# A change to a kernel

A Trainium2 kernel in raw Bass. Each change is traced through the code before it is run; then its result is given, and at the end why.

## The inputs

From the reference program:

~~~python
D_MODEL = 1024
BATCH = 1
SEQ = 1024
DEPTH = 1
CHUNK = 64
WINDOW = 128
WIN_CHUNKS = WINDOW // CHUNK
A_HEADS = 8
A_KV_HEADS = 2
A_HEAD_DIM = 64
A_GROUP = A_HEADS // A_KV_HEADS
B_HEADS = 8
B_Q_RANK = 256
B_KV_RANK = 128
B_NOPE_DIM = 64
B_ROPE_DIM = 32
B_V_DIM = 64
B_QK_DIM = B_NOPE_DIM + B_ROPE_DIM
ROPE_THETA = 10000.0
Q_BLOCK = 128
D_FF = 4 * D_MODEL
N_BRANCH = 2
EPS = 1e-6
A_Q_COLS = A_HEADS * A_HEAD_DIM
A_KV_COLS = A_KV_HEADS * A_HEAD_DIM
GATE_COLS = N_BRANCH * D_MODEL
COL_SIZES = [A_Q_COLS, A_KV_COLS, A_KV_COLS, B_Q_RANK, B_KV_RANK, B_ROPE_DIM, GATE_COLS]
COL_SPLITS = [int(v) for v in np.cumsum(COL_SIZES)[:-1]]
IN_COLS = int(sum(COL_SIZES))
A_OUT = A_HEADS * A_HEAD_DIM
B_OUT = B_HEADS * B_V_DIM
kernel_name = "hybrid_swa_sink_mla_gated_block"
_drawn_inputs = setup_inputs
def setup_inputs(seed: int = 0) -> dict:
    key = jax.random.key(seed)
    ks = jax.random.split(key, 24)
    f32 = jnp.float32
    def nrm(k, shape, scale):
        return jax.random.normal(k, shape, f32) * scale
    def gain(k, dim):
        return 1.0 + 0.02 * jax.random.normal(k, (DEPTH, dim), f32)
    offs = jax.random.randint(ks[1], (BATCH, 1), 0, 64, dtype=jnp.int32) * CHUNK
    positions = (offs + jnp.arange(SEQ, dtype=jnp.int32)[None, :]).astype(jnp.int32)
    return {
        "x": nrm(ks[0], (BATCH, SEQ, D_MODEL), 1.0),
        "positions": positions,
        "g_mix": gain(ks[2], D_MODEL),
        "w_in": nrm(ks[3], (DEPTH, D_MODEL, IN_COLS), D_MODEL ** -0.5),
        "b_gate": nrm(ks[4], (DEPTH, GATE_COLS), 0.1),
        "g_qa": gain(ks[5], A_HEAD_DIM),
        "g_ka": gain(ks[6], A_HEAD_DIM),
        "sinks_a": nrm(ks[7], (DEPTH, A_HEADS), 0.5),
        "g_cq": gain(ks[8], B_Q_RANK),
        "g_ckv": gain(ks[9], B_KV_RANK),
        "w_uq": nrm(ks[10], (DEPTH, B_Q_RANK, B_HEADS * B_QK_DIM), B_Q_RANK ** -0.5),
        "w_ukv": nrm(ks[11], (DEPTH, B_KV_RANK, B_HEADS * (B_NOPE_DIM + B_V_DIM)), B_KV_RANK ** -0.5),
        "g_qb": gain(ks[12], B_QK_DIM),
        "g_kb": gain(ks[13], B_QK_DIM),
        "w_branch_a": nrm(ks[14], (DEPTH, A_OUT, D_MODEL), A_OUT ** -0.5),
        "w_branch_b": nrm(ks[15], (DEPTH, B_OUT, D_MODEL), B_OUT ** -0.5),
        "w_out": nrm(ks[16], (DEPTH, D_MODEL, D_MODEL), D_MODEL ** -0.5),
        "g_mlp": gain(ks[17], D_MODEL),
        "w_ff1": nrm(ks[18], (DEPTH, D_MODEL, D_FF), D_MODEL ** -0.5),
        "w_ff2": nrm(ks[19], (DEPTH, D_FF, D_MODEL), D_FF ** -0.5),
    }
def setup_inputs(seed=0):
    import zlib
    import numpy as np
    out = dict(_drawn_inputs(seed))
    spreads = {}
    factors = {'g_mix': 8.0,
     'b_gate': 8.0,
     'g_qa': 8.0,
     'g_ka': 8.0,
     'sinks_a': 8.0,
     'g_cq': 8.0,
     'g_ckv': 8.0,
     'g_qb': 8.0,
     'g_kb': 8.0,
     'g_mlp': 9.264}
    for name, (base, spread) in spreads.items():
        noise = np.random.default_rng([zlib.crc32(name.encode()), seed]).standard_normal(out[name].shape)
        drawn = base * np.exp(spread * noise) if base else spread * noise
        out[name] = __import__('jax').numpy.asarray(drawn.astype(out[name].dtype))
    for name, factor in factors.items():
        out[name] = (out[name] * factor).astype(out[name].dtype)
    return out
~~~

## The kernel

This version passes the check below. Parts that the changes do not touch are left out, as marked.

~~~python
from contextlib import ExitStack
import numpy as np
import concourse.bass as bass
from concourse import mybir
F32 = mybir.dt.float32
F32R = mybir.dt.float32r
I32 = mybir.dt.int32
ACT = mybir.ActivationFunctionType
ALU = mybir.AluOpType
AX = mybir.AxisListType
P = 128
S = 1024
D = 1024
T = S // P
KD = D // P
HALF = S // 2
# ... lines 17 to 21 left out
B_HEADS, NOPE, ROPE, V_DIM = 8, 64, 32, 64
QK = NOPE + ROPE
RH = ROPE // 2
B_GROUP = 2
B_GROUPS = B_HEADS // B_GROUP
# ... lines 27 to 33 left out
ZC = max(w for _, w in CHUNKS)
# ... lines 35 to 41 left out
LAST = PAIRS - 1
MASKED = 1e30
N_A = 2 * T
Q_BLOCK = 4
# ... lines 46 to 52 stand in the diff
PT_RING = 4
SC_RING = 3
# ... lines 55 to 60 stand in the diff
SHIFTS = {57: (0, 1), 58: (2, 3), 60: (4, 5), 61: (6, 7), 62: (8, 9), 63: (10, 11)}
SECOND = {60: (0,), 61: (1,), 62: (2,), 63: (3,)}
SLOPES = [float(2.0 ** (-8.0 * (h + 1) / A_HEADS)) for h in range(A_HEADS)]
INV_FREQ = (np.float32(10000.0) ** (-np.arange(RH, dtype=np.float32) / np.float32(RH))).tolist()
# ... lines 65 to 70 left out
def build(nc, x, positions, g_mix, w_in, b_gate, g_qa, g_ka, sinks_a, g_cq, g_ckv,
# ... lines 72 to 76 left out
    with ExitStack() as ctx:
        def sem(name):
            return ctx.enter_context(nc.semaphore(name))
        def const(name, shape, dt=F32):
            return ctx.enter_context(nc.sbuf_tensor(name, shape, dt))
        ident = const("ident", [P, P])
# ... lines 83 to 130 left out
        def place(name, kib, shape, dt=F32):
            pad = int(kib * 1024) - used
            with nc.sbuf_tensor("pad_" + name, [P, pad // 4], F32):
                with nc.sbuf_tensor(name, shape, dt) as t_:
                    return t_
        hT_hi = place("hT_hi", 8, [P, KD, S], F32R)
        hT_lo = place("hT_lo", 40, [P, KD, S], F32R)
# ... lines 138 to 150 left out
        gate = [place(f"gate{i}", 88 + 4 * i, [P, S]) for i in range(2)]
        g_raw = [place(f"g_raw{i}", 153 + 4 * i, [P, KD, P]) for i in range(2)]
        k_dup = place("k_dup", 161, [P, T, A_KV, 2, A_DIM])
        rope_tmp = [place(f"rope_tmp{i}", 166 + 0.5 * i, [P, T, RH]) for i in range(6)]
        qaT = place("qaT", 96, [P, 4, S])
        kaT = place("kaT", 112, [P, A_KV, CHUNK + S])
# ... lines 157 to 160 left out
        cqT = place("cqT", 140.75, [P, 2, S])
        ckvT = place("ckvT", 148.75, [P, S])
        pos_row_i = place("pos_row_i", 140.75, [P, S], I32)
        pos_row = place("pos_row", 144.75, [P, CHUNK + S])
        yTa = place("yTa", 161, [P, 4, S])
        w_at = [189, 191.5]
# ... lines 167 to 174 stand in the diff
        qT_hi = [place(f"qT_hi{i}", kq_at[i], [P, S], F32R) for i in range(KQ_RING)]
        qT_lo = [place(f"qT_lo{i}", kq_at[i] + 4, [P, S], F32R) for i in range(KQ_RING)]
# ... lines 177 to 189 stand in the diff
        gate_b = place("gate_b", 40, [P, KD, S])
        mT_hi = place("mT_hi", 8, [P, KD, S], F32R)
        mT_lo = place("mT_lo", 40, [P, KD, S], F32R)
        raw = [place(f"raw{i}", 153 + 4 * i, [P, 1024]) for i in range(2)]
# ... lines 194 to 201 left out
        w2_hi = [place(f"w2_hi{b}", 72 + 4 * b, [P, HALF], F32R) for b in range(7)]
        w2_lo = [place(f"w2_lo{b}", 74 + 4 * b, [P, HALF], F32R) for b in range(7)]
        u_hi = [place(f"u_hi{b}", 100 + 4 * b, [P, HALF], F32R) for b in range(7)]
        u_lo = [place(f"u_lo{b}", 102 + 4 * b, [P, HALF], F32R) for b in range(7)]
        w1_raw = [place(f"w1_raw{i}", 140 + 8 * i, [P, KD, P]) for i in range(2)]
        w2_raw = [place(f"w2_raw{b}", 74 + 4 * b, [P, HALF]) for b in range(7)]
        u_raw = [place(f"u_raw{b}", 102 + 4 * b, [P, HALF]) for b in range(7)]
        sum1 = place("sum1", 128, [P, 4, HALF])
        sum6 = place("sum6", 153, [P, 4, HALF])
        sum7 = place("sum7", 193, [P, 4, HALF])
        relu_t = place("relu_t", 201, [P, HALF])
        r11 = place("r11", 203, [P, HALF])
        r12 = place("r12", 205, [P, HALF])
        gate_d = nc.dram_tensor("gate_store", (2 * KD, P, S), F32, kind="Internal").ap()
        r_d = nc.dram_tensor("r_store", (2, 2, P, Q_BLOCK), F32, kind="Internal").ap()
        PS = ctx.enter_context(nc.psum_tensor("PS", [P, 8, 512], F32))
# ... lines 218 to 245 left out
        bw_landed = [sem(f"bw_landed{i}") for i in range(BW_RING)]
# ... lines 247 to 278 left out
        approx_read = sem("approx_read")
        nmax_ready = sem("nmax_ready")
        nmax_landed = [sem(f"nmax_landed{i}") for i in range(2)]
        st_done = sem("st_done")
# ... lines 283 to 288 stand in the diff
        y_added = sem("y_added")
        sum_landed = sem("sum_landed")
        rsum_b_ready = sem("rsum_b_ready")
        r_stored = sem("r_stored")
# ... lines 293 to 364 left out
        def wait_small_read(eng, n):
            if n in A_BY_ACT:
                eng.wait_ge(aT_act_ready, A_BY_ACT.index(n) + 1)
            else:
                eng.wait_ge(aT_dve_ready, A_BY_DVE.index(n) + 1)
# ... lines 370 to 381 left out
        def peeled(eng, n, body):
            body(0, True)
            with eng.Fori(1, n) as i:
# ... lines 385 to 398 left out
        def slot(t):
            h, r = t // HEAD_SLOTS, t % HEAD_SLOTS
            half, kt = (0, r) if r < Q_BLOCK else (1, r - Q_BLOCK)
            return h, half, kt, P * max(0, kt - Q_BLOCK * half)
        def diagonal(t):
            return (t // Q_BLOCK) % 3 != 1
        def p_tile(t):
# ... lines 406 to 411 stand in the diff
            return slice(half * HALF + c, (half + 1) * HALF)
        def prep_bank(g, p):
            return 7 if p % 2 else 4
        APPROX = {1: 0, 2: 1, 4: 2, 5: 3, 7: 4, 8: 5, 10: 6, 11: 7}
        CHUNKS_OF = tuple((n, c) for n in range(T) for c in range(0, (n + 1) * P, HALF))
        N_CHUNKS = len(CHUNKS_OF)
        def chunk(a):
            n, c = CHUNKS_OF[a % N_CHUNKS]
            return a // N_CHUNKS, n, c, min(HALF, (n + 1) * P - c)
# ... lines 421 to 439 stand in the diff
        def small_bank(n):
            return SMALL_BANKS[n % 4]
        def small_at(p):
# ... lines 443 to 459 left out
        def preparations(t):
            h, r = t // HEAD_SLOTS, t % HEAD_SLOTS
# ... lines 462 to 468 left out
        AT = {p: b for b, p in enumerate(PRODUCTS)}
# ... lines 470 to 486 left out
        def wait_used(eng, i, p):
            if i:
                eng.wait_ge(down_done, BLOCKS7 * (i - 1) + 4 * AT[p] + 4)
# ... lines 490 to 503 left out
        def _(sp):
# ... lines 505 to 547 left out
            def group_load(g):
# ... lines 549 to 551 left out
                sp.dma_start(wukv[s][:, :], w_ukv_d[:, g * B_GROUP * P:(g + 1) * B_GROUP * P]).then_inc(wb_landed[s], 16)
# ... lines 553 to 566 left out
            def nmax_move(h, *tiles):
                with nc.allow_non_contiguous_dma(reason="128 numbers from a column to a row"):
                    for n in tiles:
                        half, i = n // Q_BLOCK, n % Q_BLOCK
                        if half == 0:
                            sp.wait_ge(approx_read, N_CHUNKS * h + i + 1)
                        else:
                            sp.wait_ge(nmax_ready, Q_BLOCK * h + i + 1)
                        sp.dma_start(qT_hi[h % KQ_RING][QK:QK + 1, n * P:(n + 1) * P].bitcast(F32), b_nmax[:, half, i:i + 1]
                                     ).then_inc(nmax_landed[half], 16)
# ... lines 577 to 582 left out
            def sum_move(h):
                sp.wait_ge(s_read, h + 1)
                if h:
                    sp.wait_ge(rsum_b_ready, h)
                for part in range(4):
                    sp.dma_start(b_sum[:, part, :], s_raw[32 * part:32 * part + 1, :].rearrange(
                        "o (p t) -> o p t", t=Q_BLOCK)).then_inc(sum_landed, 16)
            def reciprocal_store(h):
                sp.wait_ge(rsum_b_ready, h + 1)
                sp.dma_start(r_d[h % 2].rearrange("s p t -> p s t"), b_rsum[:, :, :]).then_inc(r_stored, 16)
            def reciprocal_spread(h):
                sp.wait_ge(r_stored, 16 * (h + 1))
                if h >= 2:
                    sp.wait_ge(y_normed, 2 * h - 2)
                for half in range(2):
                    sp.dma_start(r_row[half][head_rows(h), :],
                                 r_d[h % 2][half].rearrange("p t -> (p t)").rearrange("(o q) -> o q", o=1
                                                                                      ).partition_broadcast(V_DIM)
                                 ).then_inc(r_landed[half], 16)
            def branch_load(e):
                b, d = ORDER[e]
                if e >= BW_RING:
                    sp.wait_ge(bw_ready, e - BW_RING + 1)
                w = (w_branch_a, w_branch_b)[b][0]
                sp.dma_start(b_raw[e % BW_RING][:, :, :], w[:, d * P:(d + 1) * P].rearrange("(k p) n -> p k n", p=P)
                             ).then_inc(bw_landed[e % BW_RING], 16)
            def fetch_a(d):
                if d >= 4:
                    sp.wait_ge(gate_mul, ORDER.index((0, d - 4)) + 1)
                sp.dma_start(gate_a[:, d, :], gate_d[d]).then_inc(ga_landed[d % 4], 16)
            def fetch_b(d):
                if d >= 4:
                    sp.wait_ge(gate_mul, ORDER.index((1, d - 4)) + 1)
                sp.dma_start(gate_b[:, d, :], gate_d[KD + d]).then_inc(gb_landed[d % 4], 16)
            for h in range(B_HEADS):
                more = h + 1 < B_HEADS
                if h < 2:
                    sp.wait_ge(proj_done, T * (h + 1))
                    group_load(h + 2)
                if h == 5:
# ... lines 623 to 645 stand in the diff
            fetch_a(3)
            for e in range(BW_RING, 8):
                branch_load(e)
            sp.wait_ge(yB_ready, BLOCKS)
# ... lines 650 to 707 left out
        def _(pool):
            pool.memset(ident[:, :], 0.0).then_inc(ident_ready, 1)
# ... lines 710 to 736 left out
            pool.wait_ge(const_ready, 1 + RH)
# ... lines 738 to 783 left out
            def b_power(n):
# ... lines 785 to 787 left out
                power(b_rstd[:, ts, :], b_ms[:, ts, :], 4 * 2 * B_GROUP, (P, 4, 2 * B_GROUP)).then_inc(b_rstd_ready, 1)
# ... lines 789 to 800 left out
            def b_rotate(n):
# ... lines 802 to 805 left out
                pool.tensor_tensor(q, q, bcast(gr, [P, 4, B_GROUP, ROPE]), ALU.mult).then_inc(b_rotary, 1)
# ... lines 807 to 817 left out
                pool.tensor_tensor(q2, a2, a3, ALU.add).then_inc(b_normed, 1)
# ... lines 819 to 823 left out
            for p in range(4 * 2 * KD):
                k = a_step(p)
                if k is not None and 1 <= k <= N_A:
# ... lines 827 to 839 left out
            def yA_lanes(j):
                pool.tensor_scalar(yT_hi[j][:, :], yTa[:, j, :], 1.0, 1.0, ALU.mult, ALU.mult).then_inc(yA_hi_done, 1)
                pool.wait_ge(yA_hi_done, j + 1)
                pool.tensor_tensor(yT_lo[j][:, :], yTa[:, j, :], yT_hi[j][:, :], ALU.subtract).then_inc(yA_split, 1)
            def chain(n):
                b_power(n)
                b_scale(n)
                b_rotate(n)
            def add_step(h, step, out, a, b):
# ... lines 849 to 873 stand in the diff
                if e == 0:
                    pool.wait_ge(bT_done, T * B_GROUPS)
                if e >= BW_RING:
                    pool.wait_ge(branch_done, e - BW_RING + 1)
                split(b_raw[s][:, :, :], bw_hi[s][:, :, :], bw_lo[s][:, :, :], bw_hi_done, e + 1, bw_ready)
# ... lines 879 to 908 stand in the diff
                branch_splits(e)
            for k in range(8):
                pool.wait_ge(raw_landed[k % 2], 16 * (k // 2 + 1))
                if k == 0:
                    pool.wait_ge(st_done, N_SLOTS)
# ... lines 914 to 962 left out
            def fold(into, p, q):
                pool.tensor_tensor(acc(into)[:, q, :], acc(into)[:, q, :], acc(p)[:, q, :], ALU.add).then_inc(folded, 1)
# ... lines 965 to 999 left out
        def _(act):
# ... lines 1001 to 1007 left out
            def zw_high(n):
                act.wait_ge(zraw_landed[n], 16)
                w = CHUNKS[0][1]
                act.activation(zw_hi[0][:, 4 * n:4 * n + 4, 0:w], z_raw[n][:, :, 0:w], ACT.Copy).then_inc(zw_hi_done, 1)
# ... lines 1012 to 1017 left out
            def z_out(c, t):
# ... lines 1019 to 1021 left out
                if c0 == C_END:
                    act.activation(Zv[:, t, :], src[:, 0:V_COLS], ACT.Copy)
                    act.activation(Zr[:, t, 0:w - V_COLS], src[:, V_COLS:w], ACT.Copy).then_inc(z_evac, 1)
                else:
                    dst = Zq[:, t, c0:c0 + w] if c0 < C_END else Zr[:, t, c0 - C_END - V_COLS:c0 - C_END - V_COLS + w]
                    act.activation(dst, src, ACT.Copy).then_inc(z_evac, 1)
# ... lines 1028 to 1067 left out
            def small_read(n):
# ... lines 1069 to 1072 left out
                act.activation(dst, PS[:, small_bank(n), :], ACT.Copy, scale=gain).then_inc(aT_act_ready, 1)
# ... lines 1074 to 1084 left out
            act.activation(gw_hi[0][:, :, :], g_raw[0][:, :, :], ACT.Copy).then_inc(gw_hi_done, 1)
# ... lines 1086 to 1088 left out
            act.activation(v_even[0:CHUNK, 1:T, :], Zv[CHUNK:P, 0:T - 1, :], ACT.Copy).then_inc(v_even_ready, 1)
            act.activation(v_even[CHUNK:P, :, :], Zv[0:CHUNK, :, :], ACT.Copy).then_inc(v_even_ready, 1)
            def group_act(g, p):
                m = T * g + p
                if p < T:
# ... lines 1094 to 1099 left out
                    act.activation(sqB[:, :], PS[:, prep_bank(g, p), 0:B_GROUP * (QK + P)], ACT.Square).then_inc(proj_act_read, 1)
                else:
                    hh, what, h = (p - 8) // 4, (p // 2) % 2, (B_GROUP * g + p % 2) % KQ_RING
                    cols = slice(hh * HALF, (hh + 1) * HALF)
                    act.wait_ge(bT_done, 8 * g + p - 7)
                    if p == T and g >= 2:
                        act.wait_ge(st_done, HEAD_SLOTS * (2 * g - 2))
# ... lines 1107 to 1109 left out
                    else:
                        act.activation(kT_hi[h][0:QK, cols], PS[0:QK, prep_bank(g, p), :], ACT.Copy).then_inc(qk_hi_done, 1)
            def exps_a(k):
# ... lines 1113 to 1117 left out
                sc = scA[k % SC_RING]
                for g in range(A_GROUP):
                    ins = act.activation(sc[:, g, 0:WIN + 1], sc[:, g, 0:WIN + 1], ACT.Exp,
                                         bias=a_nmax[:, s, g:g + 1], accum_out=a_sum[:, ss, g:g + 1])
                ins.then_inc(exp_done, 1)
            def pt_out(k):
# ... lines 1124 to 1126 left out
                act.activation(ptA[k % PT_RING][:, :, :, :].rearrange("p c g q -> p (c g q)"), PS[:, 4, :], ACT.Copy
                               ).then_inc(pt0_ready, 1)
            for p in range(4 * POINTS, 2 * KD * POINTS):
# ... lines 1130 to 1135 left out
                if k is not None and 2 <= k < N_A + 2:
                    pt_out(k - 2)
                if k is not None and k < N_A:
# ... lines 1139 to 1142 left out
                    group_act(1, q)
            def exp_b(t):
                h, half, kt, c0 = slot(t)
                act.wait_ge(st_done, t + 1)
# ... lines 1147 to 1156 stand in the diff
                    act.activation(p[:, c0 + CHUNK:HALF], sc[:, c0 + CHUNK:HALF], ACT.Exp).then_inc(p_ready, 1)
                else:
                    act.activation(p[:, :], sc, ACT.Exp).then_inc(p_ready, 1)
            def y_out(u):
# ... lines 1161 to 1164 left out
                        act.wait_ge(gate_stored[b], 16 * KD)
                act.activation(y_raw[h // 2][head_rows(h), y_cols(half)], PS[other_rows(h), 5 + half, :], ACT.Copy
                               ).then_inc(y_copied, 1)
            def sums_out(h):
# ... lines 1169 to 1175 stand in the diff
                act.activation(yT_hi[4 + h // 2][head_rows(h), y_cols(half)], y_raw[h // 2][head_rows(h), y_cols(half)],
                               ACT.Copy).then_inc(yB_hi_done, 1)
            for t in range(N_SLOTS):
                exp_b(t)
                for g, p in preparations(t):
                    group_act(g, p)
                for h in range(B_HEADS):
                    r = t - HEAD_SLOTS * h
                    if r == 7:
                        y_out(2 * h)
                    if r == 15:
# ... lines 1187 to 1194 stand in the diff
            sums_out(B_HEADS - 1)
            y_high(BLOCKS - 2)
            y_high(BLOCKS - 1)
            for d in range(KD):
                act.wait_ge(merged_ready, d + 1)
                act.activation(mT_hi[:, d, :], gate_b[:, d, :], ACT.Copy).then_inc(mT_hi_done, 1)
# ... lines 1201 to 1203 left out
            def h2T_high(t):
                for a in range(2):
                    act.wait_ge(x2T_done, 2 * t + a + 1)
                    act.activation(h2T_hi[:, 4 * a:4 * a + 4, t * P:(t + 1) * P],
                                   PS[:, x2_bank(t, a), :].rearrange("p (j q) -> p j q", q=P), ACT.Copy
# ... lines 1209 to 1215 left out
            def relu(i, tile, half, before):
                act.wait_ge(up_done, 2 * i + tile + 1)
                if before is not None:
# ... lines 1219 to 1222 left out
            def sum_high(i, p, step):
                act.wait_ge(u_vec, vec_count(i, step))
                wait_used(act, i, p)
                act.activation(u_hi[AT[p]][:, :], u_raw[AT[p]][:, :], ACT.Copy).then_inc(u_act, 1)
# ... lines 1227 to 1268 left out
        def _(pe):
            def split_products(w_hi, w_lo, x_hi, x_lo, outs, k, first, last):
                passes = ((w_hi, x_hi), (w_hi, x_lo), (w_lo, x_hi))
                ins = None
                for n, (st, mv) in enumerate(passes):
# ... lines 1274 to 1276 left out
            def transpose_tiles(bank, tiles, rows=P):
                ins = None
                for i, ap in enumerate(tiles):
                    ins = pe.transpose(PS[0:rows, bank, i * P:(i + 1) * P], ap, ident[:, :])
# ... lines 1281 to 1288 left out
            def z_tile(c, t):
# ... lines 1290 to 1294 left out
                elif c == 1:
# ... lines 1296 to 1299 left out
                for k in range(KD):
                    if t == 0 and k % 4 == 0:
                        pe.wait_ge(zw_ready, 2 * c + k // 4 + 1)
                    ins = split_products(hT_hi[:, k, rows], hT_lo[:, k, rows], zw_hi[c % 2][:, k, 0:w],
                                         zw_lo[c % 2][:, k, 0:w], [(PS[:, z_bank(c, t), 0:w], lambda m: m)],
# ... lines 1305 to 1310 stand in the diff
                    x_transposes(t + 1)
                z_tile(0, t)
            for c in range(1, Z_CHUNKS):
                for t in range(T):
                    z_tile(c, t)
            halves = [lambda m: m[:, 0:HALF], lambda m: m[:, HALF:S]]
            pe.wait_ge(z_evac, Z_CHUNKS * T)
            def small_transpose(n):
# ... lines 1319 to 1327 left out
                elif n < 12:
                    tiles = [k_dup[:, t, j - 4, :, :].rearrange("p a b -> p (a b)") for t in ts]
                elif j < 2:
# ... lines 1331 to 1334 left out
            def group_step(g, p):
                m, bank = T * g + p, prep_bank(g, p)
                back = 2
                if p < back:
                    if g:
                        pe.wait_ge(qk_ready, 8 * g - 1 + p)
                    elif p == 0:
# ... lines 1342 to 1358 left out
                else:
                    hh, what, h = (p - 8) // 4, (p // 2) % 2, p % 2
# ... lines 1361 to 1363 left out
                    transpose_tiles(bank, [src[:, 4 * hh + i, h, :] for i in range(4)], QK).then_inc(bT_done, 1)
# ... lines 1365 to 1379 left out
            def p_transposes(k, c):
# ... lines 1381 to 1388 left out
                for g in range(A_GROUP):
                    ins = pe.transpose(PS[:, 4, 256 * c + g * CHUNK:256 * c + (g + 1) * CHUNK],
                                       scA[k % SC_RING][rows, g, CHUNK * c:CHUNK * c + P], ident[rows, rows])
# ... lines 1392 to 1408 left out
            def approx(a):
                h, n, c, w = chunk(a)
                q, k = qT_hi[h % KQ_RING], kT_hi[h % KQ_RING]
                if c == 0 and n % Q_BLOCK == 0 and h % B_GROUP == 0:
# ... lines 1413 to 1420 stand in the diff
                s = h % KQ_RING
                keys, cols = slice(kt * P, (kt + 1) * P), slice(half * HALF + c0, (half + 1) * HALF)
                if t in (0, 2 * HEAD_SLOTS):
                    pe.wait_ge(k_one_ready, 2 if t == 0 else KQ_RING)
                if kt == 0:
                    u = 2 * h + half
                    pe.wait_ge(nmax_landed[u % 2], 16 * Q_BLOCK * (u // 2 + 1))
                if t >= S_RING:
                    pe.wait_ge(p_ready, t - S_RING + 1)
                out = PS[:, 2 + t % S_RING, c0:HALF]
                pe.matmul(out, kT_hi[s][0:QK + 1, keys], qT_hi[s][0:QK + 1, cols], start=True, stop=False)
                pe.matmul(out, kT_hi[s][0:QK, keys], qT_lo[s][0:QK, cols], start=False, stop=False)
                pe.matmul(out, kT_lo[s][0:QK, keys], qT_hi[s][0:QK, cols], start=False, stop=True
                          ).then_inc(st_done, 1)
            def values_group(j):
                h, part = j // 3, j % 3
                half = min(part, 1)
                u, g = 2 * h + half, h // B_GROUP
# ... lines 1439 to 1444 stand in the diff
                    pe.wait_ge(p_zero_ready, Q_BLOCK * (1 + j // 2))
                for i in range(Q_BLOCK):
                    own = (i % 2, i in (1, 2))[part != 1]
                    c0 = P * i if part != 1 else 0
                    rows = head_rows(h) if own else other_rows(h)
                    ins = pe.matmul(PS[rows, 5 + half, c0:HALF], vB[g % 3][:, i + Q_BLOCK * (part == 2), h % B_GROUP, :],
# ... lines 1451 to 1465 stand in the diff
                b = gate_pair(u)
                if q == 0:
                    pe.wait_ge(gw_ready, u + 1)
# ... lines 1469 to 1476 left out
            for p in range(2 * KD * POINTS):
                k = a_step(p)
                early = k is not None and k < N_A and p % POINTS == 0
# ... lines 1480 to 1484 left out
                if k is not None:
# ... lines 1486 to 1495 left out
                for a in first_chunks(p):
                    approx(a)
                for q in second_group(p):
                    group_step(1, q)
            for t in range(N_SLOTS):
                scores_t(t)
                if t > Q_BLOCK and t % Q_BLOCK == 1:
                    values_group(t // Q_BLOCK - 1)
                a = chunk_at(t)
                if a is not None:
                    approx(a)
                if t > HEAD_SLOTS and t % HEAD_SLOTS == SUM_AT:
                    sums(t // HEAD_SLOTS - 1)
                for g, p in preparations(t):
                    group_step(g, p)
            values_group(3 * B_HEADS - 1)
            def branch(e):
                b, d = ORDER[e]
                pe.wait_ge(bw_ready, e + 1)
# ... lines 1515 to 1521 stand in the diff
                    pe.wait_ge(qk_ready, T * B_GROUPS)
                    pe.wait_ge(y_added, BLOCKS - 1)
                elif e == 3:
                    pe.wait_ge(y_added, BLOCKS)
                    pe.wait_ge(s_read, B_HEADS)
# ... lines 1527 to 1530 left out
                s = e % BW_RING
                for k in range(4):
                    y = 4 * b + k
                    ins = split_products(bw_hi[s][:, k, :], bw_lo[s][:, k, :], yT_hi[y][:, :], yT_lo[y][:, :],
# ... lines 1535 to 1537 left out
            for e in range(2 * KD):
                branch(e)
                if e == 0:
                    sums(B_HEADS - 1)
# ... lines 1542 to 1647 left out
        def _(dve):
# ... lines 1649 to 1686 left out
            dve.wait_ge(const_ready, 1 + RH)
            ang, turns, part, _r, s_ang, c_ang = [r[:, :, :] for r in rope_tmp]
# ... lines 1689 to 1700 left out
            def z_sums(i, first):
                for s in range(2):
                    t = 2 * i + s
                    dve.wait_ge(z_squared, 2 * (t + 1))
                    dve.tensor_reduce(z_ss[:, t, 0:ST_CQ], sq_q[:, :].rearrange("p (h c) -> p h c", c=A_DIM), AX.X,
                                      ALU.add).then_inc(z_summed, 1)
# ... lines 1707 to 1710 left out
                for a, b, width in ((0, ST_CQ, A_DIM), (ST_CQ, ST_CKV, Q_RANK), (ST_CKV, ST_KR, KV_RANK),
                                    (ST_KR, N_STAT, ROPE)):
                    dve.tensor_scalar(z_ms[:, bass.ds(2 * i, 2), a:b], z_ss[:, bass.ds(2 * i, 2), a:b], 1.0 / width,
                                      EPS, ALU.mult, ALU.add).then_inc(z_ms_ready, 1)
# ... lines 1715 to 1765 left out
            def group_vec(g, p):
                m = T * g + p
                if p < T:
# ... lines 1769 to 1778 left out
                    dve.tensor_copy(vB[g % 3][:, p, :, 0:V_DIM], kv[:, :, NOPE:P]).then_inc(proj_dve_read, 1)
# ... lines 1780 to 1782 left out
                    dve.tensor_reduce(b_ss[:, p, 0:B_GROUP], sqB[:, 0:nq].rearrange("p (h c) -> p h c", c=QK),
                                      AX.X, ALU.add).then_inc(b_summed, 1)
                    dve.tensor_reduce(b_ss[:, p, B_GROUP:],
                                      sqB[:, nq:].rearrange("p (h c) -> p h c", c=P)[:, :, 0:NOPE],
                                      AX.X, ALU.add).then_inc(b_summed, 1)
                else:
                    hh, what, h = (p - 8) // 4, (p // 2) % 2, (B_GROUP * g + p % 2) % KQ_RING
# ... lines 1790 to 1798 left out
                if p % 4 == 3 and p < T:
                    n, ts = 2 * g + p // 4, slice(p - 3, p + 1)
                    dve.wait_ge(b_summed, 2 * (m + 1))
                    link(dve, dve.tensor_tensor(b_ss[:, ts, B_GROUP:], b_ss[:, ts, B_GROUP:],
                                                bcast(z_ss[:, ts, ST_KR:ST_KR + 1], [P, 4, B_GROUP]), ALU.add))
                    if n >= 2:
                        dve.wait_ge(b_rstd_ready, n - 1)
                    dve.tensor_scalar(b_ms[:, ts, :], b_ss[:, ts, :], 1.0 / QK, EPS, ALU.mult, ALU.add
                                      ).then_inc(b_ms_ready, 1)
            def maxima(k):
                m, n = kind(k)
                s, sc = k % 2, scA[k % SC_RING]
# ... lines 1811 to 1815 left out
                for g in range(A_GROUP):
                    dve.scalar_tensor_tensor(out=sc[:, g, 0:WIN], in0=dist[:, m, :],
                                             scalar=-SLOPES[A_GROUP * n + g],
                                             in1=PS[:, 2 * s + g % 2, 256 * (g // 2):256 * (g // 2) + WIN],
                                             op0=ALU.mult, op1=ALU.add)
                link(dve, dve.tensor_copy(sc[:, :, WIN:WIN + 1],
                                          sink_r[:, A_GROUP * n:A_GROUP * (n + 1)].rearrange(
                                              "p (g o) -> p g o", o=1)))
                dve.tensor_reduce(a_nmax[:, s, :], sc[:, :, 0:WIN + 1], AX.X, ALU.max, negate=True
# ... lines 1825 to 1832 left out
                dve.tensor_copy(yT_cols(k, 1), pv_cols(k, 1)).then_inc(y_ready, 1)
            def row_max(a):
                h, n, c, w = chunk(a)
                u, i = 2 * h + n // Q_BLOCK, n % Q_BLOCK
# ... lines 1837 to 1843 stand in the diff
                if n < Q_BLOCK:
                    dve.tensor_reduce(out, sc, AX.X, ALU.max, negate=True).then_inc(approx_read, 1)
                else:
                    half = c // HALF
                    dve.tensor_reduce(b_part[:, n % 2, half:half + 1], sc, AX.X, ALU.max, negate=True).then_inc(approx_read, 1)
# ... lines 1849 to 1854 stand in the diff
                y = y_raw[h // 2][head_rows(h), y_cols(half, c)]
                dve.wait_ge(y_copied, u + 1)
                dve.tensor_tensor(y, PS[head_rows(h), 5 + half, c:HALF], y, ALU.add).then_inc(y_added, 1)
            def sum_reciprocal(h):
                dve.wait_ge(sum_landed, 64 * (h + 1))
                if h:
                    dve.wait_ge(r_stored, 16 * h)
                link(dve, dve.tensor_reduce(b_rsum[:, 1, :], b_sum[:, 1:4, :].rearrange("p a t -> p t a"), AX.X, ALU.add))
                dve.reciprocal(b_rsum[:, 0, :], b_sum[:, 0, :])
                dve.reciprocal(b_rsum[:, 1, :], b_rsum[:, 1, :]).then_inc(rsum_b_ready, 1)
            def y_norm(u):
                h, half = u // 2, u % 2
                y = y_raw[h // 2][head_rows(h), y_cols(half)]
                dve.wait_ge(r_landed[half], 16 * (h + 1))
                dve.wait_ge(y_added, u + 1)
                dve.tensor_tensor(y, y, r_row[half][head_rows(h), :], ALU.mult).then_inc(y_normed, 1)
            def y_low(u):
                h, half = u // 2, u % 2
                rows, cols = head_rows(h), y_cols(half)
                dve.wait_ge(yB_hi_done, u + 1)
                dve.tensor_tensor(yT_lo[4 + h // 2][rows, cols], y_raw[h // 2][rows, cols], yT_hi[4 + h // 2][rows, cols],
                                  ALU.subtract).then_inc(yB_ready, 1)
            for p in range(2 * KD * POINTS):
# ... lines 1878 to 1881 left out
                if k is not None:
# ... lines 1883 to 1891 left out
                if p == PROJ_AT + T:
                    for i in range(2):
                        dve.memset(kT_hi[i][QK:QK + 1, :].bitcast(F32), 1.0).then_inc(k_one_ready, 1)
# ... lines 1895 to 1899 left out
            for part in (0, 2):
                for i in range(Q_BLOCK):
                    dve.memset(p_set[part][i][CHUNK:P, i * P:i * P + CHUNK], 0.0).then_inc(p_zero_ready, 1)
            for t in range(N_SLOTS):
                a = chunk_at(t)
                if a is not None:
                    row_max(a)
                if t in (1, 2):
                    dve.memset(kT_hi[t + 1][QK:QK + 1, :].bitcast(F32), 1.0).then_inc(k_one_ready, 1)
                for g, p in preparations(t):
                    group_vec(g, p)
                for h in range(B_HEADS):
                    r = t - HEAD_SLOTS * h
                    if r == 8:
# ... lines 1914 to 1926 stand in the diff
            y_low(BLOCKS - 3)
            sum_reciprocal(B_HEADS - 1)
            y_norm(BLOCKS - 2)
            y_norm(BLOCKS - 1)
            y_low(BLOCKS - 2)
            y_low(BLOCKS - 1)
            def gate_multiply(e):
# ... lines 1934 to 1938 left out
                if b:
                    dve.wait_ge(gate_mul, e + 1)
                    dve.tensor_tensor(g, gate_a[:, d, :], g, ALU.add).then_inc(merged_ready, 1)
# ... lines 1942 to 1963 left out
            for n in range(2 * T):
# ... lines 1965 to 1971 left out
                dve.tensor_tensor(xr[:, t, :], pair(b), xr[:, t, :], ALU.add).then_inc(xr_added, 1)
# ... lines 1973 to 1983 left out
            def accumulate(d, n):
# ... lines 1985 to 1990 left out
                out, part = acc(p)[:, q, :], PS[:, 4 + q, :]
                if d == 0 and p in (1, 6, 7):
                    dve.tensor_copy(out, part).then_inc(acc_done, 1)
                else:
                    dve.tensor_tensor(out, part, out, ALU.add).then_inc(acc_done, 1)
# ... lines 1996 to 2011 left out
            def s1(i):
                dve.tensor_tensor(u_raw[AT[5]][:, :], u_raw[AT[6]][:, :], r11[:, :], ALU.add).then_inc(u_vec, 1)
# ... lines 2014 to 2051 left out
            for q in range(4):
                dve.tensor_tensor(acc(7)[:, q, :], acc(7)[:, q, :], acc(6)[:, q, :], ALU.add).then_inc(sums_joined, 1)
            for t in range(T - 1):
                dve.wait_ge(down_done, BLOCKS7 * LAST + t + 1)
                dve.wait_ge(folded, 13 + t if t < 4 else 2 * (t - 4) + 18)
                dve.tensor_tensor(xr[:, t, :], pair(last_pair(t)), xr[:, t, :], ALU.add).then_inc(x3_added, 1)
# ... lines 2058 to 2065 left out
def kernel(**inputs):
# ... lines 2067 to 2070 left out
    for name in _INS:
        a = np.ascontiguousarray(inputs[name])
        arrays["in_" + name] = a
        args.append(nc.dram_tensor("in_" + name, a.shape, mybir.dt.from_np(a.dtype), kind="ExternalInput").ap())
    args.append(nc.dram_tensor("out_0", (1, S, D), F32, kind="ExternalOutput").ap())
# ... lines 2076 to 2078 left out
~~~

## The check

Each version is built for the chip and then run in the instruction-level simulator with its race detector on. The run must end, and the outputs must be finite and agree with the reference within bounds. A version can fail by a data race, a semaphore race, a deadlock, NaN or inf, wrong values, a read of memory that it has not written, or a refusal by the build. The simulator fills memory that was never written with NaN and refuses most reads of bytes that still belong to an earlier tile. The race detector takes semaphore waits and drains, with what follows from them, as order. Queue order serves between TensorE's matmuls and transposes, except in the row-tile case below; on another engine it does not order a compute instruction's write after an earlier compute instruction's read, whatever the distance. It also counts as data races, when nothing orders them, two engines on one PSUM bank and 32-partition quadrant, reads included; two matmuls from different row tiles of one tiling mode into one bank and quadrant; and two Pool instructions in which different Q7 cores both read or both write the same 16 partitions, the cores being counted from each operand's start partition. A wait on an engine's compute instruction covers its earlier compute instructions. Most reads of SBUF or PSUM bytes last written under another tensor's name are refused, padding included.

## Change 1, to the kernel above

~~~diff
--- before.py
+++ after.py
@@ -46,7 +46,7 @@
 BLOCKS = B_HEADS * T // Q_BLOCK
 HEAD_SLOTS = Q_BLOCK + T
 N_SLOTS = B_HEADS * HEAD_SLOTS
-SUM_STEPS = 9
+SUM_STEPS = 7
 SUM_AT = 7
 S_RING = 2
 KQ_RING = 4
@@ -55,6 +55,7 @@
 BW_RING = 4
 POINTS = 4
 SMALL_AT = 18
+WARM = 16
 A_AT = 27
 PROJ_AT = 47
 TURNS = {55: (8, 9), 56: (10, 11), 58: (12, 13), 59: (14, 15)}
@@ -167,8 +168,8 @@
         wuq = [place(f"wuq{i}", w_at[i], [P, 2, B_GROUP * QK]) for i in range(2)]
         wukv = [place(f"wukv{i}", w_at[i] + 1.5, [P, B_GROUP * (NOPE + V_DIM)]) for i in range(2)]
         sqB = place("sqB", 194, [P, B_GROUP * (QK + NOPE + V_DIM)])
-        rtmp = [place(f"rtmp{i}", 199.875 + 0.5 * i, [P, 4, B_GROUP, RH]) for i in range(4)]
-        vB = [place(f"vB{i}", (195.75, 202, 152.75)[i], [P, T, B_GROUP, V_DIM]) for i in range(3)]
+        rtmp = [place(f"rtmp{i}", 199.75 + 0.5 * i, [P, 4, B_GROUP, RH]) for i in range(4)]
+        vB = [place(f"vB{i}", (195.75, 201.75, 152.75)[i], [P, T, B_GROUP, V_DIM]) for i in range(3)]
         q_nat = place("q_nat", 177, [P, T, B_GROUP, QK])
         k_nat = place("k_nat", 183, [P, T, B_GROUP, QK])
         kq_at = (96, 112, 8, 24)
@@ -177,13 +178,13 @@
         kT_hi = [place(f"kT_hi{i}", kq_at[i] + 8, [P, S], F32R) for i in range(KQ_RING)]
         kT_lo = [place(f"kT_lo{i}", kq_at[i] + 12, [P, S], F32R) for i in range(KQ_RING)]
         p_set = [[place(f"p_set{g}_{i}", 40 + 8 * g + 2 * i, [P, HALF]) for i in range(Q_BLOCK)] for g in range(3)]
-        p_sum = [place(f"p_sum{i}", 64 + 2 * i, [P, HALF]) for i in range(3)]
+        p_sum = [place(f"p_sum{i}", 64 + 2 * i, [P, HALF]) for i in range(3)] + [place("p_sum3", 205.75, [P, HALF])]
         s_raw = place("s_raw", 70, [P, HALF])
         r_row = [place(f"r_row{i}", 156.75 + 2 * i, [P, HALF]) for i in range(2)]
         y_raw = [place(f"y_raw{j}", (92, 132, 202, 144.75)[j], [P, S]) for j in range(4)]
         yT_hi = [place(f"yT_hi{j}", (72, 76, 80, 84, 88, 128, 136, 140.75)[j], [P, S], F32R) for j in range(8)]
         yT_lo = [place(f"yT_lo{j}", (161, 165, 169, 173, 92, 132, 202, 144.75)[j], [P, S], F32R) for j in range(8)]
-        b_raw = [place(f"b_raw{i}", (189, 191, 193, 199.875)[i], [P, 4, P]) for i in range(BW_RING)]
+        b_raw = [place(f"b_raw{i}", (189, 191, 193, 199.75)[i], [P, 4, P]) for i in range(BW_RING)]
         bw_hi = [place(f"bw_hi{i}", (177, 181, 185, 148.75)[i], [P, 4, P], F32R) for i in range(BW_RING)]
         bw_lo = [place(f"bw_lo{i}", (179, 183, 187, 150.75)[i], [P, 4, P], F32R) for i in range(BW_RING)]
         gate_a = place("gate_a", 8, [P, KD, S])
@@ -283,6 +284,7 @@
         p_ready = sem("p_ready")
         group_done = sem("group_done")
         sum_step = sem("sum_step")
+        full_added = sem("full_added")
         s_done = sem("s_done")
         s_read = sem("s_read")
         y_copied = sem("y_copied")
@@ -406,6 +408,8 @@
             return p_set[(t // Q_BLOCK) % 3][t % Q_BLOCK]
         def head_rows(h):
             return slice(V_DIM * (h % 2), V_DIM * (h % 2) + V_DIM)
+        def first_sum(h):
+            return p_sum[3 * (h % 2)]
         def other_rows(h):
             return head_rows(h + 1)
         def y_cols(half, c=0):
@@ -421,19 +425,8 @@
         def chunk_at(t):
             h, r = t // HEAD_SLOTS, t % HEAD_SLOTS
             return N_CHUNKS * (h + 1) + r if h + 1 < B_HEADS else None
-        USERS = [("approx", a) for a in range(N_CHUNKS)]
-        for slot_ in range(N_SLOTS):
-            if chunk_at(slot_) is not None:
-                USERS.append(("approx", chunk_at(slot_)))
-            if slot_ > HEAD_SLOTS and slot_ % HEAD_SLOTS == SUM_AT:
-                USERS.append(("sums", slot_ // HEAD_SLOTS - 1))
-        def short_bank(user):
-            return 7 if user == ("sums", B_HEADS - 1) else USERS.index(user) % 2
-        def wait_short(eng, user):
-            q = USERS.index(user)
-            if q >= 2:
-                what, n = USERS[q - 2]
-                eng.wait_ge(approx_read if what == "approx" else s_read, n + 1)
+        def sums_bank(h):
+            return 6 if h + 1 < B_HEADS else 7
         def gate_pair(u):
             return 0 if u in (1, 3, 5) else 5
         SMALL_BANKS = (2, 3, 4, 7)
@@ -623,23 +616,25 @@
                     sp.wait_ge(bT_done, T * B_GROUPS)
                     for e in range(BW_RING):
                         branch_load(e)
+                if h >= 2:
+                    reciprocal_store(h - 2)
                 if more:
-                    nmax_move(h + 1, 0, 1, 2, 3, 4, 5)
+                    nmax_move(h + 1, 0, 1)
+                if h >= 2:
+                    reciprocal_spread(h - 2)
+                if more:
+                    nmax_move(h + 1, 2, 3, 4, 5, 6)
                 if h:
                     sum_move(h - 1)
                 if more:
-                    nmax_move(h + 1, 6)
-                if h:
-                    reciprocal_store(h - 1)
-                if more:
                     nmax_move(h + 1, 7)
-                if h:
-                    reciprocal_spread(h - 1)
             for b in range(2):
                 sp.wait_ge(gate_stored[b], 16 * KD)
             sp.wait_ge(st_done, N_SLOTS)
             for d in range(3):
                 fetch_a(d)
+            reciprocal_store(B_HEADS - 2)
+            reciprocal_spread(B_HEADS - 2)
             sum_move(B_HEADS - 1)
             reciprocal_store(B_HEADS - 1)
             reciprocal_spread(B_HEADS - 1)
@@ -849,25 +844,20 @@
                 pool.wait_ge(sum_step, SUM_STEPS * h + step)
                 pool.tensor_tensor(out, a, b, ALU.add).then_inc(sum_step, 1)
             def sums_first(h):
-                p, d = p_set[0], p_sum[0]
+                p, d = p_set[0], first_sum(h)
                 pool.wait_ge(p_ready, HEAD_SLOTS * h + Q_BLOCK)
-                if h:
-                    pool.wait_ge(s_done, h)
+                if h >= 2:
+                    pool.wait_ge(s_done, h - 1)
                 pool.tensor_scalar(d[:, 0:P], p[0][:, 0:P], 1.0, 1.0, ALU.mult, ALU.mult).then_inc(sum_step, 1)
                 pool.tensor_tensor(d[:, P:], p[0][:, P:], p[1][:, P:], ALU.add).then_inc(sum_step, 1)
                 for i in (2, 3):
                     add_step(h, i, d[:, i * P:], d[:, i * P:], p[i][:, i * P:])
-            def sums_full(h):
-                p = p_set[1]
-                pool.wait_ge(p_ready, HEAD_SLOTS * h + 2 * Q_BLOCK)
-                pool.tensor_tensor(p_sum[1][:, :], p[0][:, :], p[1][:, :], ALU.add).then_inc(sum_step, 1)
-                pool.tensor_tensor(p_sum[2][:, :], p[2][:, :], p[3][:, :], ALU.add).then_inc(sum_step, 1)
             def sums_last(h):
                 p = p_set[2]
                 pool.wait_ge(p_ready, HEAD_SLOTS * (h + 1))
                 pool.wait_ge(group_done, 3 * (h + 1))
                 for i in (1, 2, 3):
-                    add_step(h, i + 5, p[0][:, i * P:], p[0][:, i * P:], p[i][:, i * P:])
+                    add_step(h, i + 3, p[0][:, i * P:], p[0][:, i * P:], p[i][:, i * P:])
             def branch_splits(e):
                 s = e % BW_RING
                 pool.wait_ge(bw_landed[s], 16 * (e // BW_RING + 1))
@@ -879,30 +869,24 @@
             chain(2)
             chain(3)
             sums_first(0)
-            sums_full(0)
             for h in range(1, B_HEADS):
                 sums_last(h - 1)
+                sums_first(h)
                 if h in (1, 3):
-                    chain(4 if h == 1 else 6)
+                    chain(h + 3)
+                    chain(h + 4)
                 if h == 5:
                     pool.wait_ge(gate_done, 2 * KD)
                     pool.wait_ge(pv_done, N_A // 2)
                     pool.wait_ge(y_ready, N_A)
-                    yA_lanes(0)
-                    yA_lanes(1)
-                if h == 7:
-                    branch_splits(2)
-                sums_first(h)
-                sums_full(h)
-                if h in (1, 3):
-                    chain(5 if h == 1 else 7)
-                if h == 5:
-                    yA_lanes(2)
+                    for j in range(3):
+                        yA_lanes(j)
+                if h == 6:
                     yA_lanes(3)
-                if h == 6:
                     branch_splits(0)
                     branch_splits(1)
                 if h == 7:
+                    branch_splits(2)
                     branch_splits(3)
             sums_last(B_HEADS - 1)
             for e in range(4, 2 * KD):
@@ -1147,10 +1131,12 @@
                 j = t // Q_BLOCK
                 if j >= 3 and t % Q_BLOCK == 0:
                     act.wait_ge(group_done, j - 2)
-                    if j % 3 == 2:
+                    if j % 3 == 0:
+                        act.wait_ge(sum_step, SUM_STEPS * (h - 1) + 4)
+                    elif j % 3 == 1:
+                        act.wait_ge(full_added, 2 * h)
+                    else:
                         act.wait_ge(s_done, h)
-                    else:
-                        act.wait_ge(sum_step, SUM_STEPS * (h - 1) + (4, 6)[j % 3])
                 p, sc = p_tile(t), PS[:, 2 + t % S_RING, :]
                 if diagonal(t):
                     act.activation(p[0:CHUNK, c0:c0 + CHUNK], sc[0:CHUNK, c0:c0 + CHUNK], ACT.Exp)
@@ -1169,7 +1155,7 @@
                 act.wait_ge(s_done, h + 1)
                 if h:
                     act.wait_ge(sum_landed, 64 * h)
-                act.activation(s_raw[:, :], PS[:, short_bank(("sums", h)), :], ACT.Copy).then_inc(s_read, 1)
+                act.activation(s_raw[:, :], PS[:, sums_bank(h), :], ACT.Copy).then_inc(s_read, 1)
             def y_high(u):
                 h, half = u // 2, u % 2
                 act.wait_ge(y_normed, u + 1)
@@ -1187,8 +1173,8 @@
                         y_out(2 * h + 1)
                     if r == HEAD_SLOTS + SUM_AT + 1:
                         sums_out(h)
-                    if r in (29, 30):
-                        y_high(2 * h + r - 29)
+                    if r in (32, 33):
+                        y_high(2 * h + r - 32)
             y_out(BLOCKS - 1)
             y_high(BLOCKS - 4)
             y_high(BLOCKS - 3)
@@ -1305,6 +1291,8 @@
                                          k, k == 0, k == KD - 1)
                 ins.then_inc(z_tile_done, 1)
             pe.wait_ge(ident_ready, 2)
+            for _ in range(WARM):
+                pe.matmul(PS[:, 0, 0:P], ident[:, :], ident[:, :], start=True, stop=True)
             x_transposes(0)
             for t in range(T):
                 if t + 1 < T:
@@ -1413,8 +1401,9 @@
                     pe.wait_ge(qk_ready, T * (h // B_GROUP) + (Q_BLOCK if n == 0 else T))
                 if a == 0:
                     pe.wait_ge(max_ready, N_A)
-                wait_short(pe, ("approx", a))
-                pe.matmul(PS[:, short_bank(("approx", a)), 0:w], q[0:QK, n * P:(n + 1) * P], k[0:QK, c:c + w], start=True, stop=True
+                if a >= 2:
+                    pe.wait_ge(approx_read, a - 1)
+                pe.matmul(PS[:, a % 2, 0:w], q[0:QK, n * P:(n + 1) * P], k[0:QK, c:c + w], start=True, stop=True
                           ).then_inc(approx_done, 1)
             def scores_t(t):
                 h, half, kt, c0 = slot(t)
@@ -1439,6 +1428,8 @@
                 pe.wait_ge(p_ready, Q_BLOCK * (j + 1))
                 if part < 2 and u >= 2:
                     pe.wait_ge(y_added, u - 1)
+                if part == 1 and h:
+                    pe.wait_ge(s_read, h)
                 if j == 0:
                     pe.wait_ge(gate_ready, 2 * KD)
                 if j in (0, 2):
@@ -1451,15 +1442,16 @@
                                     p_set[part][i][:, c0:HALF], start=part < 2 and i < 2, stop=part != 1 and i >= 2)
                 ins.then_inc(group_done, 1)
             def sums(h):
-                bank = short_bank(("sums", h))
+                bank = sums_bank(h)
                 pe.wait_ge(sum_step, SUM_STEPS * (h + 1))
+                pe.wait_ge(full_added, 2 * (h + 1))
                 if h < B_HEADS - 1:
-                    wait_short(pe, ("sums", h))
+                    pe.wait_ge(y_added, 2 * h + 2)
                 else:
                     pe.wait_ge(qk_ready, T * B_GROUPS)
                 if h == 0:
                     pe.wait_ge(ones_ready, 1)
-                for i, p in enumerate(p_sum + [p_set[2][0]]):
+                for i, p in enumerate((first_sum(h), p_sum[1], p_sum[2], p_set[2][0])):
                     ins = pe.matmul(PS[32 * i:32 * i + 32, bank, :], ones_w[:, :], p[:, :], start=True, stop=True)
                 ins.then_inc(s_done, 1)
             def gate_chunks(u, q):
@@ -1515,7 +1507,6 @@
                 if e == 0:
                     pe.wait_ge(yA_split, 4)
                     pe.wait_ge(approx_read, N_CHUNKS * B_HEADS)
-                    pe.wait_ge(s_read, B_HEADS - 1)
                 elif e == 1:
                     pe.wait_ge(p_ready, N_SLOTS)
                 elif e == 2:
@@ -1837,7 +1828,7 @@
                 dve.wait_ge(approx_done, a + 1)
                 if u >= 2 and i == 0 and c == 0:
                     dve.wait_ge(nmax_landed[u % 2], 16 * Q_BLOCK * (u // 2))
-                sc = PS[:, short_bank(("approx", a)), 0:w]
+                sc = PS[:, a % 2, 0:w]
                 if c + w == (n + 1) * P:
                     link(dve, dve.memset(sc[0:CHUNK, w - CHUNK:w], -MASKED))
                 out = b_nmax[:, u % 2, i:i + 1]
@@ -1849,6 +1840,12 @@
                     if half:
                         dve.wait_ge(approx_read, a + 1)
                         dve.tensor_reduce(out, b_part[:, n % 2, :], AX.X, ALU.min).then_inc(nmax_ready, 1)
+            def full_add(h, i):
+                p = p_set[1]
+                dve.wait_ge(p_ready, HEAD_SLOTS * h + 2 * Q_BLOCK)
+                if h:
+                    dve.wait_ge(s_done, h)
+                dve.tensor_tensor(p_sum[1 + i][:, :], p[2 * i][:, :], p[2 * i + 1][:, :], ALU.add).then_inc(full_added, 1)
             def y_add(u):
                 h, half = u // 2, u % 2
                 c = 0 if half else P
@@ -1914,13 +1911,16 @@
                         y_add(2 * h)
                     if r == 16:
                         y_add(2 * h + 1)
-                    if r == HEAD_SLOTS + SUM_AT + 3:
+                    if r in (9, 10):
+                        full_add(h, r - 9)
+                    if r == 24:
                         sum_reciprocal(h)
-                    if r in (28, 29):
-                        y_norm(2 * h + r - 28)
-                    if r in (30, 31):
-                        y_low(2 * h + r - 30)
+                    if r in (31, 32):
+                        y_norm(2 * h + r - 31)
+                    if r in (33, 34):
+                        y_low(2 * h + r - 33)
             y_add(BLOCKS - 1)
+            sum_reciprocal(B_HEADS - 2)
             y_norm(BLOCKS - 4)
             y_norm(BLOCKS - 3)
             y_low(BLOCKS - 4)
~~~

### Trace

1. The hunks in order.
- `SUM_STEPS` 9 to 7, and `WARM = 16`.
- `rtmp`, `vB[0..2]`, `b_raw[3]`: bases shift (199.875 to 199.75, 202 to 201.75).
- `p_sum` gains `p_sum3` at 205.75 KiB. `y_raw`, `yT_hi`, `yT_lo` stand unaltered as context.
- New semaphore `full_added`, new helper `first_sum(h)`.
- The short-bank rotation goes: approximations use bank `a % 2`, sums use bank 6 (7 for the last head).
- SP order changes: reciprocal moves come one head later.
- Pool loses `sums_full`; the additions move to DVE as `full_add`. Branch and yA splits are reordered.
- ACT waits for `p_set` reuse change; `y_high` moves to r 32, 33.
- PE gains warm matmuls, a `s_read` wait in part 1 values, and new waits in `sums`.
- DVE moves `sum_reciprocal`, `y_norm`, `y_low`.

2. Step counts on Pool. `sums_first(h)` increments twice, then `add_step` 2 and 3 wait 7h+2 and 7h+3. `sums_last(h)` uses `i + 3`, waiting 7h+4, 7h+5, 7h+6. Total 7 per head. h=0: 0 to 7; h=3: 21 to 28; h=7: 49 to 56. PE waits `SUM_STEPS * (h + 1)`, 7 to 56. The counts agree.

3. Can `p_set` be overwritten early? At t=12h, ACT waits for 7(h-1)+4, which covers `sums_first(h-1)`. At 12h+4 it waits `full_added` 2h, both DVE additions of head h-1. At 12h+8 it waits `s_done` h, the PE read of `p_set[2][0]`. `group_done` j-2 covers the value matmuls. All three sets are covered.

4. Does the slot order deadlock? For h=3, `sums(2)` runs on PE at t=43, needing `sum_step` 21: `sums_last(2)` needs `p_ready` 36 and `group_done` 9, the latter issued at t=37. It also needs `full_added` 6, which DVE reaches at t=34. Its `y_added` 6 comes from `y_add(5)` at DVE t=40. `values_group(10)` at t=45 waits `s_read` 3, after `sums(2)`; ACT gives it at t=44. `full_add(3,0)` at t=45 waits `s_done` 3. No backward edge appears.

5. Bank 6. Values for half 1 write bank 6, `y_add(2h+1)` reads it, then sums write it behind `y_added` 2h+2. ACT's copy in `y_out` comes before `y_add` through `y_copied`. The next values wait `s_read` h. Bank 6 is ordered. The last sums use bank 7 behind `qk_ready`. Banks 0 and 1 are left to the approximations: PE waits `approx_read` a-1, so chunk a-2 in the same bank has been read.

6. SP order. `reciprocal_store(h-2)` waits `rsum_b_ready` h-1; DVE gives it at t=12h after `sum_landed` 64(h-1), moved by SP in head h-1. `sum_move(h-1)` waits the same value, already past. For h'=5, `y_norm` is at t=91, 92, `y_high` at 92, 93 and `y_low` at 93, 94, inside 96 slots. Head 6 falls at t=96 and later, and is done after the loop on DVE, with SP's store and spread of `B_HEADS - 2` after the loop too. This closes.

7. Warm matmuls: 16 writes of `PS[:, 0, 0:P]` after `ident_ready` 2, before any transpose. They stay on TensorE with one row tile, in program order, and no printed engine touches bank 0 before later PE work. Closed.

8. Byte layout. `sqB`: 2·224·4 = 1792 B, 194 to 195.75. `vB0`: 8·2·64·4 = 4096 B, 195.75 to 199.75. `rtmp`: four of 512 B, 199.75 to 201.75. `vB1`: 201.75 to 205.75. `p_sum3`: 512·4 = 2048 B, 205.75 to 207.75. In bytes the end is 212736, below the about 208 KiB that the Trainium skill's SBUF page leaves usable (224 − 16 KiB). These neighbours do not overlap.

9. Other buffers in that range: does anything live touch 205.75 to 207.75? `y_raw[2]` is `[P, S]` at 202: 4096 B, 202 to 206. `yT_lo[6]` is also 202 to 206. Both overlap `p_sum3` for 256 B: `y_raw[2]` columns 960 to 1023 are `p_sum3` columns 0 to 63. `place` gives absolute addresses, so no allocator separates them. The question is lifetime.

10. `y_raw[2]` holds heads 4 and 5. `y_out(9)` (head 4, half 1) runs on ACT at r=15, t=63, and writes rows 0:64, columns 512:1024. `y_add(9)` reads and writes them at DVE t=64; `y_norm(9)` at t=80 and `y_low(9)` at t=82 still need them. `p_sum3` serves odd heads. `sums_first(5)` writes `d[:, 0:P]` on all 128 partitions after `p_ready` 60+4 = 64 and `s_done` 4. PE reads it in `sums(5)` at t=79. The two lifetimes cross on the same bytes.

11. Is there an order anyway? `p_ready` 64 is incremented by `exp_b(63)`, which ACT issues before `y_out(9)` in the same trip, so it does not cover that copy. Pool's preceding `sums_last(4)` waits `p_ready` 60 and `group_done` 15, PE events before the copy. `s_done` 4 is older. Nothing in Pool's path waits `y_copied`, `y_added` 10 or later. In the other direction, the printed lines of `y_out` and `y_add` wait on no `sum_step` of head 5; some `y_out` waits are left out, though one belongs to `gate_stored`. `y_add(9)` waits only `y_copied` 10. Pool's write therefore races the DVE access, and the ACT write too.

12. Consequence beyond order: if Pool writes before `y_add(9)`, that add or PE's `sums(5)` meets bytes under the wrong name; if Pool writes last, `y_norm(9)` reads bytes named `p_sum3`. A foreign-name read follows either way, but the two unordered writes come before it. Heads 1 and 3 are clear, since `y_raw[2]` is unused then.

13. Weighing: slot protocol, PSUM banks and counts hold. The certain fault is the 256-byte overlap of `p_sum3` with `y_raw[2]`, first met at head 5 as unordered Pool and ACT/DVE accesses. The forecast is a data race, with a stale-name read as the nearest alternative.

Verdict before the run: it fails with a data race (chance of passing: 4 in 100).

### Result

The version failed with a data race.

~~~text
RaceCondition: Single-core race (core 0)
WRITE(p_sum3) without proper synchronization with prior op WRITE(y_raw2) which is Activation instruction #423, but this WRITE is only synchronized with Activation instructions through #422.
Prior Instruction I-2768 : ACT Activation wait:S[group_done]>=15 out=[dt.float32@y_raw2_set+512:[[1024, 64], [1, 512]]] in=[dt.float32@PS_set+265216:[[4096, 64], [1, 512]], 0, 1, 0] func=ActivationFunctionType.Copy  update:S[y_copied]++1
Current Instruction I-1093 :  PL TensorScalarPtr wait:S[s_done]>=4 out=[dt.float32@p_sum3_set:[[512, 128], [1, 128]]] in=[dt.float32@p_set0_0_set:[[512, 128], [1, 128]], 1, 1] op0=AluOpType.mult reverse0=False op1=AluOpType.mult reverse1=False apply_transpose=False is_tensor_scalar_addr=False is_scalar_tensor_tensor=False is_tensor_tensor_scan=False negate_second_output=False  update:S[sum_step]++1
~~~

## Trying a fix

Steps 9 to 11 found this fault: `sums_first(5)`, I-1093, writes `p_sum3` behind `s_done` 4, while `y_out(9)`, I-2768, writes `y_raw2` from column 512. The bytes 205.75 to 206 KiB are common. The repair must separate them, with `yT_lo[6]` following `y_raw[2]`.

~~~diff
--- before.py
+++ after.py
@@ -182,7 +182,7 @@
         s_raw = place("s_raw", 70, [P, HALF])
         r_row = [place(f"r_row{i}", 156.75 + 2 * i, [P, HALF]) for i in range(2)]
-        y_raw = [place(f"y_raw{j}", (92, 132, 202, 144.75)[j], [P, S]) for j in range(4)]
+        y_raw = [place(f"y_raw{j}", (92, 132, 201.75, 144.75)[j], [P, S]) for j in range(4)]
         yT_hi = [place(f"yT_hi{j}", (72, 76, 80, 84, 88, 128, 136, 140.75)[j], [P, S], F32R) for j in range(8)]
-        yT_lo = [place(f"yT_lo{j}", (161, 165, 169, 173, 92, 132, 202, 144.75)[j], [P, S], F32R) for j in range(8)]
+        yT_lo = [place(f"yT_lo{j}", (161, 165, 169, 173, 92, 132, 201.75, 144.75)[j], [P, S], F32R) for j in range(8)]
         b_raw = [place(f"b_raw{i}", (189, 191, 193, 199.75)[i], [P, 4, P]) for i in range(BW_RING)]
         bw_hi = [place(f"bw_hi{i}", (177, 181, 185, 148.75)[i], [P, 4, P], F32R) for i in range(BW_RING)]
~~~

Both 4 KiB tiles now span 201.75 to 205.75, exactly the bytes of `vB1`, whose last readers are the value matmuls of heads 2 and 3. `rtmp3` and `b_raw[3]` end at 201.75 and `p_sum3` begins at 205.75, so nothing printed overlaps in that phase. The space total is unchanged. The remaining risk is a left-out tile near these bytes or a later fault that the race hid; the slot and semaphore counts agree, so a pass is likely. Chance of passing: 86 in 100.

The patched version passed the check.

The run confirms that with `y_raw[2]` and `yT_lo[6]` at 201.75 the race is gone and none follows; it does not test either moved line alone, and the patched version was not run on a chip. The patch cures the fault: the bytes are disjoint, no wait is added, and no part of the change or overlap is given up. The risk named in the forecast, of a left-out tile near these bytes, did not appear.

## Why change 1 failed

`place` gives absolute addresses, and two tensors placed by hand may share bytes only where their lifetimes on those bytes do not cross, and where waits, or other order that the check counts, put every use in one lifetime before the first write of the next, save that the instruction making that write may itself read the same bytes in place, as `y_low` reads `y_raw` and writes `yT_lo`. Before the change the `p_sum` buffers lay at 64 to 70 KiB, away from `y_raw[2]`.

A chip would be harmed. `y_high(9)` reads head 4 after scores that PE issues behind `sums(5)`, which needs Pool's write, so both values need the same bytes at once.

The trace in hindsight. The forecast was right. Steps 9 to 11 decided it: the 256-byte overlap, the crossing lifetimes, and `p_ready` 64 stopping one ACT instruction short of the copy.

Step 11 is false in "`p_ready` 60 and `group_done` 15, PE events before the copy". `p_ready` is incremented by ACT in `exp_b`; only `group_done` is a PE event. The conclusion holds.

Step 1 is false where it lets the bases of `vB[0..2]` shift: only `vB[1]` moves, from 202 to 201.75, while `vB[0]` stays at 195.75 and `vB[2]` at 152.75. Step 8 uses the right addresses, so nothing rests on it.

Step 12 is false in "`y_raw[2]` is unused then" for head 3: `sums(3)` on PE and `y_out(8)` on ACT both stand at t=55. Head 3 is still clear, since `y_out(8)` writes only columns 0 to 511, below the shared ones, and `y_out(9)` comes behind the scores of t=63, which PE issues after `sums(3)`.

Step 7 rests on left-out lines for the later users of bank 0. Step 11 notes left-out waits in `y_out`; the message settles them by showing the copy unordered with Pool's write. The foreign-name read of step 12 was not run. The patched version clears the doubts about step counts, bank 6 and SP order as far as the simulator goes.

To carry over. When a change adds a buffer at a hand-given address, compute its byte range and compare it with every other buffer in that range, whatever phase that buffer belongs to. Where two overlap, compare their first writes and last reads and the exact instruction each wait covers.
